# A change to a kernel

A Trainium2 kernel in Tile. Each change is traced through the code before it is run; then its result is given, and at the end why.

## The inputs

From the reference program:

~~~python
D_MODEL = 1024
BATCH = 1
SEQ = 128
DEPTH = 2
DEC_BATCH = 1
DEC_SEQ = 256
PAST_LEN = 128
GRID_W = 64
HEAD_DIM = 64
BRANCH_W = D_MODEL // 2
GLA_HEADS = 4
GLA_DV = BRANCH_W // GLA_HEADS
GLA_DK = GLA_DV // 2
GLA_LOWRANK = 16
GLA_TAU = 16.0
GLA_CHUNK = 32
SWA_Q_HEADS = BRANCH_W // HEAD_DIM
SWA_KV_HEADS = 2
SWA_GROUP = SWA_Q_HEADS // SWA_KV_HEADS
SWA_WINDOW = 128
SWA_BLOCK = 128
NA_HEADS = BRANCH_W // HEAD_DIM
NA_ROWS = 8
NA_COLS = 16
MLP_HIDDEN = 4 * D_MODEL
ROPE_BASE = 10000.0
EPS = 1e-6
Q_BLOCK = 128
SPLIT_SIZES = (
    GLA_HEADS * GLA_DK, GLA_HEADS * GLA_DK, GLA_HEADS * GLA_DV, GLA_HEADS * GLA_DV,
    GLA_LOWRANK, GLA_LOWRANK,
    SWA_Q_HEADS * HEAD_DIM, SWA_KV_HEADS * HEAD_DIM, SWA_KV_HEADS * HEAD_DIM,
    NA_HEADS * HEAD_DIM, NA_HEADS * HEAD_DIM, NA_HEADS * HEAD_DIM,
    D_MODEL, D_MODEL, D_MODEL,
)
IN_W = sum(SPLIT_SIZES)
kernel_name = "hybrid_prefix_diffusion_trunk_step"
~~~

The reference program's inputs, by name, type and shape:

~~~text
x_prompt: float32 [1, 128, 1024]
x_sample: float32 [1, 256, 1024]
state_gla: float32 [1, 2, 2, 4, 64, 128]
cache_swa_k: float32 [1, 2, 128, 2, 64]
cache_swa_v: float32 [1, 2, 128, 2, 64]
cache_na_k: float32 [1, 2, 128, 8, 64]
cache_na_v: float32 [1, 2, 128, 8, 64]
c: float32 [1, 1024]
c_ctx: float32 [1024]
w_mod: float32 [2, 1024, 6144]
b_mod: float32 [2, 6144]
norm1: float32 [2, 1024]
norm2: float32 [2, 1024]
w_in: float32 [2, 1024, 6944]
w_a2_f: float32 [2, 16, 256]
b_a_f: float32 [2, 256]
w_a2_b: float32 [2, 16, 256]
b_a_b: float32 [2, 256]
gla_onorm: float32 [2, 128]
qn_swa: float32 [2, 64]
kn_swa: float32 [2, 64]
sink_swa: float32 [2, 8]
qn_na: float32 [2, 64]
kn_na: float32 [2, 64]
rpb_na: float32 [2, 8, 15, 31]
w_pa: float32 [2, 512, 1024]
w_pb: float32 [2, 512, 1024]
w_pc: float32 [2, 512, 1024]
w_o: float32 [2, 1024, 1024]
w_fc1: float32 [2, 1024, 4096]
w_fc2: float32 [2, 4096, 1024]
~~~

## The kernel

This version passes the check below. Parts that the changes do not touch are left out, as marked.

~~~python
from contextlib import ExitStack
import numpy as np
import concourse.bass as bass
import concourse.tile as tile
from concourse import mybir
from concourse._compat import with_exitstack
F32 = mybir.dt.float32
F32R = mybir.dt.float32r
U8 = mybir.dt.uint8
I32 = mybir.dt.int32
AF = mybir.ActivationFunctionType
ALU = mybir.AluOpType
AX = mybir.AxisListType
D = 1024
KT = 8
T = 384
DEPTH = 2
HID = 4096
EPS = 1e-6
BIG = 1.0e30
LEVELS = (64, 32, 16, 8, 4, 2, 1)
OFF = dict(aq=0, ak=256, av=512, ar=1024, al=1536, bq=1568, bk=2080, bv=2208, cq=2336, ck=2848, cv=3360)
GOFF = dict(a=3872, b=4896, c=5920)
CONDS = ((0, slice(0, 128)), (1, slice(128, 384)))
_PAR = [("c", 16)]
for _l in range(DEPTH):
    _PAR += [(f"n1{_l}", 8), (f"n2{_l}", 8), (f"ba{_l}", 4), (f"on{_l}", 1), (f"qc{_l}", 1), (f"kc{_l}", 1),
             (f"bm{_l}", 48), (f"sink{_l}", 8), (f"qs{_l}", 64), (f"ks{_l}", 64), (f"kr{_l}", 64)]
PAR = {}
_o = 0
for _n, _w in _PAR:
    PAR[_n] = slice(_o, _o + _w)
    _o += _w
NPAR = _o
@with_exitstack
def trunk_kernel(ctx: ExitStack, tc: tile.TileContext, A: dict):
    nc = tc.nc
    PSUM = bass.MemoryType.PSUM
    pers = ctx.enter_context(tc.tile_pool(name="pers", bufs=1))
    wpool = ctx.enter_context(tc.tile_pool(name="wpool", bufs=3))
    small = ctx.enter_context(tc.tile_pool(name="small", bufs=4))
    npool = ctx.enter_context(tc.tile_pool(name="npool", bufs=1))
    pmm = ctx.enter_context(tc.tile_pool(name="pmm", bufs=4, space=PSUM))
    pbx = ctx.enter_context(tc.tile_pool(name="pbx", bufs=2, space=PSUM))
    dram = ctx.enter_context(tc.tile_pool(name="dram", bufs=1, space=bass.MemoryType.DRAM))
    def act(out, in_, func=AF.Copy, **kw):
        return nc.scalar.activation(out=out, in_=in_, func=func, **kw)
    def behind(later, earlier):
        tc.add_manual_dep(getattr(later, "ins", later), getattr(earlier, "ins", earlier).name,
                          mybir.DependencyInfo(mybir.DependencyClass.NoSync, mybir.DependencyReason.DATA), reason="issue order")
    def tt(out, a, b, op):
        nc.vector.tensor_tensor(out=out, in0=a, in1=b, op=op)
    def stt(out, a, s, b, op0, op1):
        nc.vector.scalar_tensor_tensor(out=out, in0=a, scalar=s, in1=b, op0=op0, op1=op1)
    def ts(out, a, s1, op0, s2=None, op1=None):
        if op1 is None:
            nc.vector.tensor_scalar(out, a, s1, None, op0=op0)
        else:
            nc.vector.tensor_scalar(out, a, s1, s2, op0=op0, op1=op1)
    def mm(out, lhsT, rhs, start=True, stop=True):
        nc.tensor.matmul(out, lhsT, rhs, start=start, stop=stop)
    def bx2(name):
        return pbx.tile([128, 2, 512], F32, tag="bx", name=name)
    def bank(t, b, shape):
        n = int(np.prod(shape[1:]))
        v = t[0:shape[0], b, 0:n]
        return v if len(shape) == 2 else v.rearrange("p (a b) -> p a b", b=shape[2])
    def bx(shape, name):
        return bank(bx2(name), 0, shape)
    def mid(ap, n):
        p, m = ap.shape
        return ap.rearrange("p (o m) -> p o m", o=1).to_broadcast([p, n, m])
    def last(ap, n):
        p, m = ap.shape
        return ap.rearrange("p (m o) -> p m o", o=1).to_broadcast([p, m, n])
    def load(name, shape, dt=F32):
        t = pers.tile(shape, dt, name=name)
        nc.sync.dma_start(out=t, in_=A[name])
        return t
    par = load("par", [128, NPAR])
    ident = load("ident", [128, 128])
    def P(n):
        return par[:, PAR[n]]
    xt = {}
    def alloc_x(ct):
        return pers.tile([128, T], F32, tag=f"x{ct}", name=f"x{ct}")
    xdram = dram.tile([D, T], F32, name="xdram")
    def load_x(ct, src):
        xt[ct] = alloc_x(ct)
        nc.sync.dma_start(out=xt[ct], in_=src[ct * 128:(ct + 1) * 128, :])
    ones = pers.tile([128, 1], F32, name="ones")
    nc.vector.memset(ones, 1.0)
    sT = pers.tile([128, KT, 32], F32, name="sT")
    nc.gpsimd.memset(sT, 0.0)
    fold = pers.tile([128, 32], F32, name="fold")
    nc.vector.tensor_reduce(out=fold, in_=ident.rearrange("p (b i) -> p i b", i=32), axis=AX.X, op=ALU.add)
    th = small.tile([128, 16], F32, tag="s16", name="th")
    act(th, P("c"), AF.Tanh, scale=0.5)
    stt(th, th, 1.0, P("c"), ALU.add, ALU.mult)
    ts(sT[:, :, 0:2], th.rearrange("p (k c) -> p k c", c=2), 0.5, ALU.mult)
    consts = {}
    def late_consts():
        consts["swam"] = load("swam", [128, 2, T])
        for name, shape in (("lvl", [128, len(LEVELS) * 32]), ("colok", [128, 64])):
            r = wpool.tile([128, 1024], F32, tag="raw", name="mraw", bufs=NRAW)[:, :shape[1]]
            nc.sync.dma_start(out=r, in_=A[name])
            consts[name] = pers.tile(shape, U8, name=name)
            nc.vector.tensor_copy(consts[name], r)
        consts["lvl"] = consts["lvl"].rearrange("p (l t) -> p l t", t=32)
        consts["rope"] = load("rope", [128, 2, 2, 64])
        consts["tb"] = []
        for i in range(2):
            t_ = pers.tile([128, 640], F32, name=f"tb{i}")
            nc.gpsimd.memset(t_, 0.0)
            nc.gpsimd.memset(t_[:, 128:512], -BIG)
            consts["tb"].append(t_)
    def rstd(ss, n, inv):
        xe = small.tile([128, 32], F32, tag="rx", name="rx", bufs=2)[:, :n]
        y = small.tile([128, 32], F32, tag="ry", name="ry", bufs=2)[:, :n]
        t = small.tile([128, 32], F32, tag="rt", name="rt", bufs=2)[:, :n]
        ts(xe, ss, inv, ALU.mult, EPS, ALU.add)
        ts(y.bitcast(I32), xe.bitcast(I32), -0.5, ALU.mult, 1597463007.0, ALU.add)
        for _ in range(3):
            tt(t, y, y, ALU.mult)
            stt(t, t, -0.5, xe, ALU.mult, ALU.mult)
            stt(y, t, 1.5, y, ALU.add, ALU.mult)
        return y
    class Unit:
        alloc = None
        pre = None
        def __init__(self, srcs, comp, split=True, needs=()):
            self.srcs, self.comp, self.split, self.needs = srcs, comp, split, needs
        def load(self):
            if self.alloc:
                self.raw = self.alloc()
            else:
                self.raw = wpool.tile([128, 1024], F32, tag="raw", name="raw", bufs=NRAW)
            for dst, src in self.srcs:
                nc.sync.dma_start(out=dst(self.raw), in_=src)
        def cut(self):
            if not self.split:
                return
            self.hi = wpool.tile([128, 1024], F32R, tag="whi", name="whi", bufs=NHI)
            self.lo = wpool.tile([128, 1024], F32R, tag="wlo", name="wlo", bufs=NHI)
            n = self.n
            act(self.hi[:, :n], self.raw[:, :n])
            tt(self.lo[:, :n], self.raw[:, :n], self.hi[:, :n], ALU.subtract)
    units = []
    def add_unit(srcs, comp, n=1024, split=True, needs=()):
        u = Unit(srcs, comp, split, needs)
        u.n = n
        units.append(u)
    modcol = [pers.tile([128, 48, 2], F32, name=f"modcol{l}") for l in range(DEPTH)]
    a1 = [pers.tile([128, KT, 2], F32, name=f"a1_{l}") for l in range(DEPTH)]
    a2 = [pers.tile([128, KT, 2], F32, name=f"a2_{l}") for l in range(DEPTH)]
    g1 = [pers.tile([128, KT, 2], F32, name=f"g1_{l}") for l in range(DEPTH)]
    mdst = {}
    def mod_cols(l, acc, n, pt, dst, bias):
        for i in range(n):
            nc.tensor.transpose(pt[:, i, :], acc[:, i * 128:(i + 1) * 128], ident)
        v = pt.rearrange("p n (j r) -> p n r j", j=4)[:, :, 0:2, :]
        nc.vector.tensor_reduce(out=dst, in_=v, axis=AX.X, op=ALU.add)
        tt(dst, dst, last(bias, 2), ALU.add)
    def mod_done(l, cc):
        if cc in (3, 9):
            d, n = (a1, f"n1{l}") if cc == 3 else (a2, f"n2{l}")
            stt(d[l], modcol[l][:, 4 * cc - 4:4 * cc + 4, :], 1.0, last(P(n), 2), ALU.add, ALU.mult)
        if cc == 5:
            ts(g1[l], modcol[l][:, 16:24, :], 0.5, ALU.mult)
    def mod_units(l, cc, alloc, tmp, raw_alloc=None):
        w = A["w_mod"][l].rearrange("(k p) n -> p k n", p=128)
        out = []
        for u in range(4):
            def comp(un, u=u):
                if u == 0:
                    mdst["acc"] = [alloc(c) for c in range(2)]
                acc = mdst["acc"]
                for i in range(2):
                    kt = 2 * u + i
                    wv = un.raw[:, i * 512:(i + 1) * 512]
                    if kt == 0:
                        ts(acc[0], wv, sT[:, 0, 0:1], ALU.mult)
                        act(acc[1], wv, AF.Copy, scale=sT[:, 0, 1:2])
                    else:
                        stt(acc[0], wv, sT[:, kt, 0:1], acc[0], ALU.mult, ALU.add)
                        act(wv, wv, AF.Copy, scale=sT[:, kt, 1:2])
                        nc.gpsimd.tensor_tensor(out=acc[1], in0=wv, in1=acc[1], op=ALU.add)
                if u == 3:
                    part = small.tile([128, 32], F32, tag="part", name="part", bufs=2)
                    for c in range(2):
                        tr = tmp()
                        nc.vector.transpose(tr, acc[c])
                        nc.vector.tensor_reduce(out=part[:, 16 * c:16 * c + 16], in_=tr.rearrange("p (b j) -> p b j", j=32),
                                                axis=AX.X, op=ALU.add)
                    pv = part.rearrange("p (c q a) -> p a q c", c=2, a=4)
                    ps = bx([128, 4, 2], "md")
                    for a in range(4):
                        mm(ps[32 * a:32 * a + 32], fold, pv[:, a])
                    c4 = slice(4 * cc, 4 * cc + 4)
                    tt(modcol[l][:, c4, :], ps, last(P(f"bm{l}")[:, c4], 2), ALU.add)
                    mod_done(l, cc)
            src = w[:, 2 * u:2 * u + 2, cc * 512:(cc + 1) * 512]
            un = Unit([(lambda r: r.rearrange("p (k n) -> p k n", k=2), src)], comp, split=False)
            un.n = 1024
            un.alloc = raw_alloc
            out.append(un)
        return out
    def mod_first(kt, raws, acc_alloc):
        w = A["w_mod"][0].rearrange("(k p) n -> p k n", p=128)
        class U:
            needs, n, pre = (), 0, None
            def load(self):
                self.raw = []
                for s_ in range(2):
                    r = raws(s_)
                    nc.sync.dma_start(out=r, in_=w[:, :, s_ * D + kt * 128:s_ * D + kt * 128 + 128])
                    self.raw.append(r)
            def cut(self):
                pass
            def comp(self, _):
                ps = mdst["first"][:, 0:2, :]
                for s_ in range(2):
                    for k in range(KT):
                        j = k % 4
                        mm(ps[32 * j:32 * j + 32, s_, :], sT[:, k, :], self.raw[s_][:, k, :], k < 4, k >= 4)
                acc = acc_alloc()[:, 0:256]
                act(acc, ps.rearrange("p s n -> p (s n)"))
                pt = mdst["first"][:, 2:4, :]
                m = modcol[0][:, 0:16, :].rearrange("p (s k) c -> p k s c", s=2)[:, kt]
                mod_cols(0, acc, 2, pt, m, P("bm0")[:, 0:16].rearrange("p (s k) -> p k s", s=2)[:, kt])
                stt(a1[0][:, kt, :], m[:, 1, :], 1.0, P("n10")[:, kt:kt + 1].to_broadcast([128, 2]), ALU.add, ALU.mult)
        return U()
    nst = {}
    def norm_acc(ct):
        sq = npool.tile([128, T], F32, tag="nsq", name="nsq", bufs=2)
        act(sq, xt[ct], AF.Square)
        if ct == 0:
            nst["acc"] = npool.tile([128, T], F32, tag="nacc", name="nacc", bufs=1)
            nc.vector.tensor_copy(nst["acc"], sq)
        elif ct < KT - 1:
            tt(nst["acc"], nst["acc"], sq, ALU.add)
        if ct < KT - 2:
            return
        src = nst["acc"] if ct == KT - 2 else sq
        ps = bx([128, 4], "nss")
        for t in range(3):
            mm(ps[:, t:t + 1], src[:, t * 128:(t + 1) * 128], ones)
        if ct == KT - 2:
            nst["ss"] = small.tile([128, 4], F32, tag="nss", name="nsum", bufs=1)
            ts(nst["ss"][:, 0:3], ps[:, 0:3], 1.0 / D, ALU.mult, EPS, ALU.add)
        else:
            nst["ps"] = ps
    hs = {}
    def norm_head():
        n = small.tile([128, 16], F32, tag="nch", name="nch", bufs=1)
        xe, y, xh, t = n[:, 0:3], n[:, 4:7], n[:, 8:11], n[:, 12:15]
        stt(xe, nst["ps"][:, 0:3], 1.0 / D, nst["ss"][:, 0:3], ALU.mult, ALU.add)
        ts(y.bitcast(I32), xe.bitcast(I32), -0.5, ALU.mult, 1597463007.0, ALU.add)
        ts(xh, xe, -0.5, ALU.mult)
        for _ in range(3):
            for c in range(3):
                c1 = slice(c, c + 1)
                stt(t[:, c1], y[:, c1], xh[:, c1], y[:, c1], ALU.mult, ALU.mult)
            stt(y, t, 1.5, y, ALU.add, ALU.mult)
        pr = bx([128, T], "nrs")
        for c in range(3):
            mm(pr[:, c * 128:(c + 1) * 128], y[:, c:c + 1].to_broadcast([128, 128]), ident)
        rs = npool.tile([128, T], F32, tag="nacc", name="nrb", bufs=1)
        act(rs, pr)
        nst["pr"], nst["rs"] = pr, rs
    def new_h():
        hs["hh"] = pers.tile([128, KT, T + 2], F32R, tag="hh", name="hh")
        hs["hl"] = pers.tile([128, KT, T + 2], F32R, tag="hl", name="hl")
    def scaled(ct, sc, sh):
        if ct == 0:
            new_h()
        hh, hl = hs["hh"], hs["hl"]
        for c, s_ in CONDS:
            act(hh[:, ct, s_], xt[ct][:, s_], AF.Copy, scale=sc[:, ct, c:c + 1])
            stt(hl[:, ct, s_], xt[ct][:, s_], sc[:, ct, c:c + 1], hh[:, ct, s_], ALU.mult, ALU.subtract)
        if ct == KT - 1:
            act(hh[:, :, T:], sh)
            tt(hl[:, :, T:], sh, hh[:, :, T:], ALU.subtract)
    def norm_kt(kt, sc, sh, halloc):
        hh, hl = hs["hh"][:, kt, :T], hs["hl"][:, kt, :T]
        u = npool.tile([128, T], F32, tag="nsq", name="nu", bufs=2)
        tt(u, xt[kt], nst["pr"] if kt == 0 else nst["rs"], ALU.mult)
        h = halloc()
        for c, s_ in CONDS:
            act(hh[:, s_], u[:, s_], AF.Identity, scale=sc[:, kt, c:c + 1], bias=sh[:, kt, c:c + 1])
            ts(h[:, s_], u[:, s_], sc[:, kt, c:c + 1], ALU.mult, sh[:, kt, c:c + 1], ALU.add)
        tt(hl, h, hh, ALU.subtract)
    tasks = []
    done = set()
    fronts = set()
    def spawn(name, gen, front=False):
        if front:
            k = 0
            while k < len(tasks) and tasks[k][0] in fronts:
                k += 1
            tasks.insert(k, (name, gen))
            fronts.add(name)
        else:
            tasks.append((name, gen))
    def step(width=None):
        for name, gen in tasks[:width or WIDTH]:
            try:
                next(gen)
            except StopIteration:
                tasks.remove((name, gen))
                done.add(name)
    def drain(names):
        n = 0
        while not all(x in done for x in names):
            step()
            n += 1
            assert n < 100000
    def run(us, rate):
        la_load, la_cut = LA
        n = len(us)
        for i in range(-la_load, n):
            if i + la_load < n:
                us[i + la_load].load()
            if 0 <= i + la_cut < n and i + la_cut >= 0:
                us[i + la_cut].cut()
            if i >= 0:
                u = us[i]
                if u.needs:
                    drain(u.needs)
                if u.pre:
                    u.pre()
                u.comp(u)
                for _ in range(int((i + 1) * rate) - int(i * rate)):
                    step()
    def feat_units(w, c0, nk, xin, evac, first_needs=(), nc_=2, n=T):
# ... lines 336 to 340 left out
        for u in range(nu):
            def comp(un, u=u):
                hh, hl = xin()
                for c in range(nc_):
                    if u == 0:
                        stt_[c] = pmm.tile([128, n], F32, tag="mm", name="mmf")
                    ps = stt_[c]
                    for i in range(kk):
                        kt = kk * u + i
                        a = i * wid + c * 128
                        wh, wl = un.hi[:, a:a + 128], un.lo[:, a:a + 128]
                        mm(ps, wh, hh(kt), kt == 0, False)
                        mm(ps, wh, hl(kt), False, False)
                        mm(ps, wl, hh(kt), False, kt == nk - 1)
                    if u == nu - 1:
                        evac(c, ps)
            src = w[u * kk * 128:(u + 1) * kk * 128, c0:c0 + wid].rearrange("(k p) n -> p k n", p=128)
            un = Unit([(lambda r: r.rearrange("p (k n) -> p k n", k=kk), src)], comp,
                      needs=first_needs if u == 0 else ())
            un.n = 1024
            out.append(un)
        return out
    def tok_units(l, pieces, evac):
# ... lines 364 to 367 left out
        for u in range(4):
            def comp(un, u=u):
                for t in range(3):
                    if u == 0:
                        stt_[t] = pmm.tile([128, 512], F32, tag="mm", name="mmt")
                    ps = stt_[t][:, :wid]
                    for i in range(2):
                        kt = 2 * u + i
                        a = hs["hh"][:, kt, t * 128:(t + 1) * 128]
                        b = hs["hl"][:, kt, t * 128:(t + 1) * 128]
                        wh, wl = un.hi[:, i * wid:(i + 1) * wid], un.lo[:, i * wid:(i + 1) * wid]
                        mm(ps, a, wh, kt == 0, False)
                        mm(ps, a, wl, False, False)
                        mm(ps, b, wh, False, kt == KT - 1)
                    if u == 3:
                        evac(t, ps)
            srcs = []
            o = 0
            for off, n in pieces:
                srcs.append((lambda r, o=o, n=n: r[:, :2 * wid].rearrange("p (k n) -> p k n", k=2)[:, :, o:o + n],
                             w[:, 2 * u:2 * u + 2, off:off + n]))
                o += n
            un = Unit(srcs, comp)
            un.n = 2 * wid
            out.append(un)
        return out
    def h_in():
        hh, hl = hs["hh"], hs["hl"]
        return (lambda k: hh[:, k, :T]), (lambda k: hl[:, k, :T])
    def z_in():
        hh, hl = hs["hh"], hs["hl"]
        return (lambda k: hh[:, k, :]), (lambda k: hl[:, k, :])
    def x_update(l, ct, ps, gate):
        for c, s in CONDS:
            stt(xt[ct][:, s], ps[:, s], gate[:, ct, c:c + 1], xt[ct][:, s], ALU.mult, ALU.add)
    def mixer(l, mp):
        M = {}
        us = []
        def mt(shape, tag, bufs, name, dt=F32):
            return mp.tile(shape, dt, tag=tag, name=name, bufs=bufs)
        def t2(name, n=512):
            return mt([128, 512], "t2", 4, name)[:, :n]
        def t3(name):
            return mt([128, 770], "t3", 6, name)
        def w25(name):
            return mt([128, 640], "w25", 4, name)
# ... lines 414 to 427 left out
        def new_oT(m):
            M["oTh" + m] = mt([128, 4, T], "oTh", 2, "oTh", F32R)
            M["oTl" + m] = mt([128, 4, T], "oTl", 2, "oTl", F32R)
        def prep():
# ... lines 432 to 438 left out
            tq = M["tq"]
            ts(M["gq"], P(f"qs{l}"), 0.125, ALU.mult)
            ts(M["gc"], P(f"qc{l}"), 0.125, ALU.mult)
            ts(M["on"], P(f"on{l}"), 0.5, ALU.mult)
            for i, (g, s) in enumerate(((P(f"qs{l}"), 0.125), (P(f"ks{l}"), 1.0))):
                gv = g.rearrange("p (a h e) -> p a h e", a=2, h=2)
                for t in range(2):
                    stt(tq[:, 2 * i, t, :], rope[:, 0, t, :], s, g, ALU.mult, ALU.mult)
                    sv = rope[:, 1, t, :].rearrange("p (a h e) -> p a h e", a=2, h=2)
                    ov = tq[:, 2 * i + 1, t, :].rearrange("p (a h e) -> p a h e", a=2, h=2)
                    for h in range(2):
                        stt(ov[:, :, h, :], sv[:, :, h, :], s, gv[:, :, 1 - h, :], ALU.mult, ALU.mult)
            yield
            ps = bx([128, 128], "pk")
            nc.tensor.transpose(ps, kctx, ident)
            act(M["kTB"][:, 384:512], ps)
            ps = bx([128, 4, 128], "pk")
            for j in range(4):
                nc.tensor.transpose(ps[:, j, :], kc2[:, j * 128:(j + 1) * 128], ident)
# ... lines 458 to 460 left out
        def b_norm():
            ss = small.tile([128, 32], F32, tag="ss", name="ss", bufs=2)
            for t in range(3):
                sq = t3("sq")[:, :640]
                act(sq, qk[t], AF.Square)
                nc.vector.tensor_reduce(out=ss[:, 10 * t:10 * t + 10], in_=sq.rearrange("p (h d) -> p h d", d=64),
                                        axis=AX.X, op=ALU.add)
                yield
            y = rstd(ss[:, 0:30], 30, 1.0 / 64)
            for t in range(3):
                a = qk[t]
                a3 = a.rearrange("p (h d) -> p h d", d=64)
                tt(a3, a3, last(y[:, 10 * t:10 * t + 10], 64), ALU.mult)
                yield
                if t == 0:
# ... lines 476 to 478 left out
                    tt(o[:, 512:].rearrange("p (h d) -> p h d", d=64), a3[:, 8:10, :], mid(P(f"ks{l}"), 2), ALU.mult)
                    nc.gpsimd.dma_start(out=A["o_swa_k"][l], in_=o[:, 512:])
                    a = o
                else:
# ... lines 483 to 507 left out
        def c_norm(zs, isk):
            ss = small.tile([128, 32], F32, tag="ss", name="ss", bufs=2)
            for t in range(3):
                sq = t2("csq")
                act(sq, zs[t], AF.Square)
                nc.vector.tensor_reduce(out=ss[:, 8 * t:8 * t + 8], in_=sq.rearrange("p (h d) -> p h d", d=64),
                                        axis=AX.X, op=ALU.add)
                yield
            y = rstd(ss[:, 0:24], 24, 1.0 / 64)
            for t in range(3):
                z = zs[t]
                z3 = z.rearrange("p (h d) -> p h d", d=64)
                tt(z3, z3, last(y[:, 8 * t:8 * t + 8], 64), ALU.mult)
                yield
                if isk and t == 0:
# ... lines 523 to 533 left out
        def attn_prompt(m):
# ... lines 535 to 542 left out
            mx = small.tile([128, 16], F32, tag="mx", name="mx", bufs=2)
# ... lines 544 to 548 left out
            dn = small.tile([128, 16], F32, tag="dn", name="dn", bufs=2)
# ... lines 550 to 576 left out
        def attn_pair(m, j):
# ... lines 578 to 594 left out
            mxs = [small.tile([128, 4], F32, tag="mx2", name="mx2") for _ in range(2)]
# ... lines 596 to 611 left out
            for h, sc, mx in zip(heads, scs, mxs):
                dn = small.tile([128, 2], F32, tag="dn2", name="dn2")
# ... lines 614 to 642 left out
        def gla_pre():
# ... lines 644 to 655 left out
            FP = mt([128, 2, 2, T], "qTB", 1, "FP")
# ... lines 657 to 674 left out
            for d in range(2):
                tt(e[d], FP[:, d], e[d], ALU.subtract)
                for p in range(2):
                    L = e[d][:, p, :]
                    F = FP[:, d, p, :]
# ... lines 680 to 689 left out
        def gla_main():
            qa, ka = M["aqk"][:, 0:2, :], M["aqk"][:, 2:4, :]
            FP = M["FP"]
# ... lines 693 to 700 left out
            As = [As5[:, i] for i in range(3)]
            def products(Q, K, t, put, c0=0, s=None):
                s = t if s is None else s
                pa = bx2("pA")
                ps = [bank(pa, hp, [128, 2, 128]) for hp in range(2)]
                for g in range(2):
                    for hp in range(2):
                        r = slice(64 * hp, 64 * hp + 64)
                        mm(ps[hp][:, g, :], K[r, g, s * 128 - c0:s * 128 - c0 + 128], Q[r, g, t * 128 - c0:t * 128 - c0 + 128])
                for hp in range(2):
                    put(hp, ps[hp])
            Ac = [mt([128, 6, 32], f"Ac{hp}", 1, "Ac") for hp in range(2)]
            def blocks(Q, K, w, x):
                pa = bx2("pA")
                ps = [bank(pa, hp, [128, 6, w]) for hp in range(2)]
                for i in range(6):
                    for hp in range(2):
                        r = slice(64 * hp, 64 * hp + 64)
                        for k in range(128 // w):
                            s0, t0 = (i // 2 * 128 + w * k_ for k_ in (k, k ^ x))
                            mm(ps[hp][w * k:w * k + w, i, :], K[r, i % 2, s0:s0 + w], Q[r, i % 2, t0:t0 + w])
                return ps
            def place(src, w, x, put):
                for hp in range(2):
                    for k in range(128 // w):
                        r, c = slice(w * k, w * k + w), w * (k ^ x)
                        put(As5[r, 0:3, hp, :, c:c + w], src[hp][r].rearrange("p (t g) w -> p t g w", g=2))
# ... lines 728 to 730 left out
            def decay(b):
                E = []
                nb = 768 // (2 * b)
                for d in range(2):
                    v = FP[:, d, :, :].rearrange("p a (n w) -> p (a n) w", w=2 * b)
                    ref = v[:, :, b - 1 + d:b + d].to_broadcast([128, nb, 2 * b])
                    dv = t3("dd")[:, :768].rearrange("p (n w) -> p n w", w=2 * b)
                    tt(dv, v, ref, ALU.subtract)
                    act(dv[:, :, 0:b], dv[:, :, 0:b], AF.Exp, scale=-1.0 / 16)
                    act(dv[:, :, b:], dv[:, :, b:], AF.Exp, scale=1.0 / 16)
                    E.append(dv)
                return E
            E = decay(LEVELS[0])
            yield
            for li, b in enumerate(LEVELS):
                Q, K = t3("Q")[:, :768], t3("K")[:, :768]
# ... lines 747 to 754 left out
                if li + 1 < len(LEVELS):
                    E = decay(LEVELS[li + 1])
# ... lines 757 to 765 left out
            E = []
# ... lines 767 to 774 left out
            Q, K = (t3("Q")[:, :512].rearrange("p (a t) -> p a t", a=2) for _ in range(2))
# ... lines 776 to 787 left out
            QS = []
            for d in range(2):
# ... lines 790 to 792 left out
                else:
                    tb_ = small.tile([128, 2], F32, tag="tots", name="tots")
# ... lines 795 to 800 left out
            KS = t3("ks")[:, :512].rearrange("p (d a t) -> p d a t", d=2, a=2)
            fb = small.tile([128, 2], F32, tag="tots", name="fb")
# ... lines 803 to 828 left out
            for t in range(3):
                po = bx([128, 4, 128], "poA")
                for h in range(4):
                    hv = slice(h * 128, (h + 1) * 128)
                    mm(po[:, h, :], As[t][:, h % 2, h // 2, :], M["vA"][:, t, hv], True, t == 0)
                    if t:
                        c = slice((t - 1) * 128, t * 128)
                        mm(po[:, h, :], Ax[t][:, h % 2, h // 2, :], M["vA"][:, 3 - t, hv], False, False)
                        mm(po[:, h, :], QS[0][:, h // 2, c], S0[:, 0, h, :], False, False)
# ... lines 838 to 841 left out
                ss = small.tile([128, 32], F32, tag="ss", name="ss", bufs=2)
                nc.vector.tensor_reduce(out=ss[:, 0:4], in_=sq3, axis=AX.X, op=ALU.add)
                y = rstd(ss[:, 0:4], 4, 1.0 / 128)
                o = t2("on")
                o3 = o.rearrange("p (h v) -> p h v", h=4)
                tt(o3, po, last(y, 128), ALU.mult)
                tt(o, o, M["sr"][t], ALU.mult)
                yield
                ps = bx([128, 4, 128], "poT")
                for h in range(4):
                    nc.tensor.transpose(ps[:, h, :], o[:, h * 128:(h + 1) * 128], ident)
                c = slice(t * 128, (t + 1) * 128)
                act(M["oThA"][:, :, c], ps, AF.Identity, scale=M["on"])
                stt(M["oTlA"][:, :, c], ps, M["on"], M["oThA"][:, :, c], ALU.mult, ALU.subtract)
                yield
        def after(names, gen):
            while not all(n in done for n in names):
                yield
            yield from gen
        N = lambda s: f"{s}.{l}"
        def ev_c0(t, ps):
# ... lines 863 to 865 left out
            if t == 0:
                nc.gpsimd.dma_start(out=A["o_swa_v"][l], in_=M["vB"][:, 0, :])
                spawn(N("prep"), prep(), front=FRONT)
            if t == 2:
# ... lines 870 to 874 left out
        def ev_cq(t, ps):
            if t == 0:
                drain([N(f"bn{i}") for i in range(3)])
            cqk[t] = w25("cq")[:, :512]
            act(cqk[t], ps)
            if t == 2:
                spawn(N("cq"), c_norm(dict(cqk), False), front=FRONT)
        def ev_ck(t, ps):
            if t == 0:
                drain([N(f"cq{i}") for i in range(3)])
            cqk[t] = w25("ck")[:, :512]
            nc.vector.tensor_copy(cqk[t], ps)
            if t == 2:
                spawn(N("ck"), c_norm(dict(cqk), True), front=FRONT)
        def ev_cv(t, ps):
            act(M["vC"][:, t, :], ps)
            if t == 0:
                nc.gpsimd.dma_start(out=A["o_na_v"][l], in_=M["vC"][:, 0, :])
            if t == 2:
                new_oT("C")
                spawn(N("aCp"), after([N("ck0")], attn_prompt("C")))
                for j in range(4):
                    spawn(N(f"aC{j}"), after([N(f"ck{i}") for i in range(3)] + [N(f"scC{i}") for i in range(j)], attn_pair("C", j)))
                spawn(N("gpre"), after([N("aBp")] + [N(f"aB{j}") for j in range(4)], gla_pre()))
        M["sr"] = {}
        def ev_ar(t, ps):
            s = t2("srt")
            act(s, ps, AF.Tanh, scale=0.5)
            M["sr"][t] = w25("sr")[:, :512]
            stt(M["sr"][t], s, 1.0, ps, ALU.add, ALU.mult)
        def ev_aqk(i, ps):
            if i == 0:
                M["aqk"] = mt([128, 4, T], "aqk", 1, "aqk")
            act(M["aqk"][:, i, :], ps, AF.Copy, scale=0.125 if i < 2 else 1.0)
        if l == 0:
            fps = {}
            for kt in range(KT):
                def comp(un, kt=kt):
                    if kt == 0:
                        for c in range(4):
                            fps[c] = pmm.tile([128, T], F32, tag="mm", name="mmf")
                        two = bx2("mmt")
                        for t in range(3):
                            fps[4 + t] = two[:, t, :] if t < 2 else mdst["pair"][:, 0, :]
                    hh, hl = hs["hh"][:, kt, :T], hs["hl"][:, kt, :T]
                    for c in range(4):
                        wh, wl = un.hi[:, c * 128:(c + 1) * 128], un.lo[:, c * 128:(c + 1) * 128]
                        mm(fps[c], wh, hh, kt == 0, False)
                        mm(fps[c], wl, hh, False, False)
                        mm(fps[c], wh, hl, False, kt == KT - 1)
                        if kt == KT - 1:
                            ev_aqk(c, fps[c])
                    for t in range(3):
                        c = slice(t * 128, (t + 1) * 128)
                        ps = fps[4 + t]
                        wh, wl = un.hi[:, 512:1024], un.lo[:, 512:1024]
                        mm(ps, hh[:, c], wh, kt == 0, False)
                        mm(ps, hh[:, c], wl, False, False)
                        mm(ps, hl[:, c], wh, False, kt == KT - 1)
                        if kt == KT - 1:
                            qk[t] = w25("qk")
                            (act if t != 1 else nc.vector.tensor_copy)(qk[t][:, 0:512], ps)
                w = A["w_in"][l][kt * 128:(kt + 1) * 128, :]
                un = Unit([(lambda r: r[:, 0:512], w[:, OFF["aq"]:OFF["aq"] + 512]),
                           (lambda r: r[:, 512:1024], w[:, OFF["bq"]:OFF["bq"] + 512])], comp)
                un.n = 1024
                un.pre = lambda kt=kt: norm_kt(kt, a1[l], modcol[l][:, 0:8, :], lambda: t3("nh")[:, :T])
                us.append(un)
        else:
            def ev_aqk_z(i, ps):
                if i == 0:
                    M["aqk"] = mt([128, 4, T], "aqk", 1, "aqk")
                o = M["aqk"][:, i, :]
                sw = small.tile([128, 2], F32, tag="sw", name="sw")
                nc.vector.tensor_copy(sw, ps[:, T:])
                tt(o, ps[:, :T], nst["rs"], ALU.mult)
                for c, s_ in CONDS:
                    ts(o[:, s_], o[:, s_], sw[:, c:c + 1], ALU.add, 0.125 if i < 2 else 1.0, ALU.mult)
            def ev_bq(t, ps):
                qk[t] = w25("qk")
                (act if t != 1 else nc.vector.tensor_copy)(qk[t][:, 0:512], ps)
            us += feat_units(A["w_in"][l], OFF["aq"], KT, z_in, ev_aqk_z, nc_=4, n=T + 2)
            bu = tok_units(l, [(OFF["bq"], 512)], ev_bq)
            for u, un in enumerate(bu):
                def pre(u=u):
                    for kt in (2 * u, 2 * u + 1):
                        norm_kt(kt, a1[l], modcol[l][:, 0:8, :], lambda: t3("nh")[:, :T])
                un.pre = pre
            us += bu
        us += tok_units(l, [(OFF["al"], 32), (OFF["bk"], 256)], ev_c0)
# ... lines 965 to 967 left out
        def ev_av(t, ps):
            act(M["vA"][:, t, :], ps)
        us += tok_units(l, [(OFF["av"], 512)], ev_av)
        def ev_ar2(t, ps):
            ev_ar(t, ps)
            if t == 2:
                spawn(N("gmain"), after([N("gpre"), N("aCp")] + [N(f"aC{j}") for j in range(4)], gla_main()))
# ... lines 975 to 979 left out
        def o_in(m):
            def f():
                hh, hl = M["oTh" + m.upper()], M["oTl" + m.upper()]
                return (lambda k: hh[:, k, :]), (lambda k: hl[:, k, :])
            return f
        def ev_gate(cp):
            def f(c, ps):
                thr[2 * cp + c] = mt([128, T], "thr", 2, "thr")
                act(thr[2 * cp + c], ps, AF.Tanh, scale=0.5)
            return f
        def ev_y(m, cp):
            def f(c, ps):
                ct = 2 * cp + c
                if m == "b":
                    merged[ct] = alloc_x(ct)
                    stt(merged[ct], thr[ct], 1.0, ps, ALU.add, ALU.mult)
                    return
                stt(thr[ct], thr[ct], 1.0, ps, ALU.add, ALU.mult)
                tt(merged[ct], merged[ct], thr[ct], ALU.add)
                if m == "a":
# ... lines 1000 to 1007 left out
        for m in "bca":
            for cp in range(4):
# ... lines 1010 to 1012 left out
                if m == "b":
                    wv = A["w_pb"][l].rearrange("(t j d) n -> t d j n", t=2, j=4)
                    yu[0].srcs = [(lambda r, h=h: r[64 * h:64 * h + 64, :].rearrange("p (k n) -> p k n", k=4),
                                   wv[h][:, :, cp * 256:(cp + 1) * 256]) for h in range(2)]
                us += yu
        def m_in():
            def g(i):
                return lambda k: mh["lo" if k < 4 else "hi"][i][:, k % 4, :]
            return g(0), g(1)
        def ev_o(cp):
            def f(c, ps):
                ct = 2 * cp + c
                x_update(l, ct, ps, g1[l])
                norm_acc(ct)
                scaled(ct, a2[l], modcol[l][:, 24:32, :])
            return f
        for cp in range(4):
            us += feat_units(A["w_o"][l], cp * 256, KT, m_in, ev_o(cp))
        return us
    def mlp(l, fp):
        h2 = {}
        us = []
        def ev1(hp):
            def f(c, ps):
                if not h2:
                    h2["h"] = fp.tile([128, 32, T], F32R, tag="h2h", name="h2h", bufs=1)
                    h2["l"] = fp.tile([128, 32, T], F32R, tag="h2l", name="h2l", bufs=1)
                i = 2 * hp + c
                r = fp.tile([128, T], F32, tag="rl", name="rl", bufs=2)
                sw = small.tile([128, 2], F32, tag="sw", name="sw")
                nc.vector.tensor_copy(sw, ps[:, T:])
                tt(r, ps[:, :T], nst["rs"], ALU.mult)
                for c_, s_ in CONDS:
                    act(r[:, s_], r[:, s_], AF.Relu, bias=sw[:, c_:c_ + 1])
                act(r, r, AF.Square)
                act(h2["h"][:, i, :], r)
                tt(h2["l"][:, i, :], r, h2["h"][:, i, :], ALU.subtract)
            return f
        def h2_in():
            return (lambda k: h2["h"][:, k, :]), (lambda k: h2["l"][:, k, :])
        def ev2(cp):
            def f(c, ps):
                ct = 2 * cp + c
                x_update(l, ct, ps, modcol[l][:, 40:48, :])
                if l == DEPTH - 1:
                    (nc.gpsimd if ct < KT - 2 else nc.scalar).dma_start(out=A["o_y"][ct * 128:(ct + 1) * 128, :], in_=xt[ct])
                else:
                    nc.gpsimd.dma_start(out=xdram[ct * 128:(ct + 1) * 128, :], in_=xt[ct])
                    norm_acc(ct)
                    scaled(ct, a1[l + 1], modcol[l + 1][:, 0:8, :])
            return f
        us += feat_units(A["w_fc1"][l], 0, KT, z_in, ev1(0), nc_=4, n=T + 2)
        us[0].pre = norm_head
        for hp in range(2, 16):
            us += feat_units(A["w_fc1"][l], hp * 256, KT, z_in, ev1(hp), n=T + 2)
# ... lines 1068 to 1070 left out
    def weave(us, extra, start, every):
        out = []
        extra = list(extra)
        n = 0
        for i, u in enumerate(us):
            out.append(u)
            while extra and i >= start + n * every:
                out.append(extra.pop(0))
                n += 1
        return out + extra
    import contextlib
    sched = tc.manual_schedule() if MANUAL else contextlib.nullcontext()
    with sched:
        for l in range(DEPTH):
            with tc.tile_pool(name=f"mix{l}", bufs=1) as mp:
                def mods(l_, ccs):
                    def acc(c):
                        return npool.tile([128, 512], F32, tag="nsq", name="macc", bufs=2)
                    def tmp():
                        return mp.tile([128, 512], F32, tag="t2", name="mtr", bufs=4)
                    return [u for cc in ccs for u in mod_units(l_, cc, acc, tmp)]
                us = mixer(l, mp)
                if l == 0:
                    n = [0]
                    def raws(s_):
                        tag, b_, w_ = (("oTh", 2, 1536), ("oTl", 2, 1536), ("kTC", 1, 2560), ("vC", 1, 2048))[(0, 1, 0, 1, 2, 3)[n[0] % 6]]
                        n[0] += 1
                        return mp.tile([128, w_], F32, tag=tag, name="mraw", bufs=b_)[:, :1024].rearrange("p (k n) -> p k n", k=KT)
                    def acc():
                        return mp.tile([128, 512], F32, tag="t2", name="macc", bufs=4)
                    first = us[:KT]
                    us = us[KT:]
                    mod = [mod_first(kt, raws, acc) for kt in range(KT)]
                    for ct in range(KT):
                        load_x(ct, A["x"])
                    mod[0].load()
                    mod[0].load = lambda: None
                    for ct in range(KT):
                        norm_acc(ct)
                    mix = mod[:MF]
                    for kt in range(KT):
                        mix += mod[kt + MF:kt + MF + 1] + [first[kt]]
                    pre0 = first[0].pre
                    def start():
                        norm_head()
                        new_h()
                        pre0()
                        late_consts()
                    first[0].pre = start
                    mdst["pair"] = bx2("md")
                    mdst["first"] = bank(mdst["pair"], 1, [128, 4, 128])
                    run(mix, 0)
                    us = weave(us, mods(0, range(4, MA)), MOD0, MODE0)
                else:
                    norm_head()
                    us = weave(us, mods(1, range(MB, MC)), MOD1, MODE1)
                run(us, RATE)
            with tc.tile_pool(name=f"mlp{l}", bufs=1) as fp:
                us = mlp(l, fp)
                ex = []
                for l_, cc in [(0, i) for i in range(MA, 12)] + [(1, i) for i in (2, 3, 0, 1, 4, 5, 6, 7, 8, 9, 10, 11)[:MB]] if l == 0 else [(1, i) for i in range(MC, 12)]:
                    ex += mod_units(l_, cc, lambda i: fp.tile([128, 512], F32, tag=f"macc{i}", name="macc", bufs=1),
                                    lambda: npool.tile([128, 512], F32, tag="nsq", name="mtr", bufs=2),
                                    lambda: fp.tile([128, 1024], F32, tag="mraw", name="mraw", bufs=2))
                us = weave(us, ex, MODS, MODM)
                run(us, 0)
MANUAL = False
RATE, WIDTH, FRONT = 1.3, 3, False
MF = 1
MA, MB, MC = 10, 6, 10
MOD0, MODE0, MOD1, MODE1, MODS, MODM = 5, 1.7, 12, 2.2, 2, 2
LA = 6, 3
NRAW = 3
NHI = 3
def _consts():
    f = np.float32
    i = np.arange(128)
    swam = np.zeros((128, 2, 384), f)
    swam[:, 0, 128:256] = np.where(i[None, :] <= i[:, None], 0, -BIG)
    swam[:, 1, 0:128] = np.where(i[None, :] >= i[:, None], 0, -BIG)
    lvl = np.zeros((128, len(LEVELS), 32), f)
    j = i[:32]
    for k, b in enumerate(LEVELS):
        lvl[:, k, :] = (i[:, None] % 32 // (2 * b) == j[None, :] // (2 * b)) & (i[:, None] // b % 2 != j[None, :] // b % 2)
    cq = i % 64
    cs = np.clip(cq - 8, 0, 48)
    ck = np.arange(64)
    colok = ((ck[None, :] >= cs[:, None]) & (ck[None, :] < cs[:, None] + 16)).astype(f)
    n = np.arange(256)
    inv = (f(10000.0) ** (-np.arange(16, dtype=f) / f(16))).astype(f)
    ar = (n // 64).astype(f)[:, None] * inv[None, :]
    ac = (n % 64).astype(f)[:, None] * inv[None, :]
    cos = np.concatenate([np.cos(ar), np.cos(ar), np.cos(ac), np.cos(ac)], 1)
    sin = np.concatenate([-np.sin(ar), np.sin(ar), -np.sin(ac), np.sin(ac)], 1)
    rope = np.stack([cos, sin]).reshape(2, 2, 128, 64).transpose(2, 0, 1, 3).astype(f)
    return dict(ident=np.eye(128, dtype=f), swam=swam, lvl=lvl.reshape(128, -1), colok=colok, rope=rope)
def _layout(inputs):
    f = np.float32
    g = {k: np.asarray(v) for k, v in inputs.items()}
    out = _consts()
    out["x"] = np.concatenate([g["x_prompt"][0], g["x_sample"][0]], 0).T
    par = np.zeros((128, NPAR), f)
    def col(v):
        return v.reshape(-1, 128).T
    par[:, PAR["c"]] = np.stack([col(g["c_ctx"]), col(g["c"][0])], -1).reshape(128, 16)
    wa2 = np.zeros((DEPTH, 32, 512), f)
    for l in range(DEPTH):
        par[:, PAR[f"n1{l}"]] = col(g["norm1"][l])
        par[:, PAR[f"n2{l}"]] = col(g["norm2"][l])
        par[:, PAR[f"ba{l}"]] = np.concatenate([col(g["b_a_f"][l]), col(g["b_a_b"][l])], 1)
        par[:, PAR[f"bm{l}"]] = col(g["b_mod"][l])
        par[:, PAR[f"on{l}"]] = g["gla_onorm"][l][:, None]
        par[:, PAR[f"qc{l}"]] = np.tile(g["qn_na"][l], 2)[:, None]
        par[:, PAR[f"kc{l}"]] = np.tile(g["kn_na"][l], 2)[:, None]
        par[:, PAR[f"sink{l}"]] = g["sink_swa"][l][None, :]
        par[:, PAR[f"qs{l}"]] = g["qn_swa"][l][None, :]
        par[:, PAR[f"ks{l}"]] = g["kn_swa"][l][None, :]
        par[:, PAR[f"kr{l}"]] = g["kn_na"][l][None, :]
        wa2[l, 0:16, 0:256] = g["w_a2_f"][l]
        wa2[l, 16:32, 256:512] = g["w_a2_b"][l]
# ... lines 1191 to 1197 left out
_OUTS = dict(o_y=(D, T), o_state=(DEPTH, 2, 4, 64, 128), o_swa_k=(DEPTH, 128, 128), o_swa_v=(DEPTH, 128, 128),
             o_na_k=(DEPTH, 128, 512), o_na_v=(DEPTH, 128, 512))
def _results(r):
    y = r["o_y"].T
    return (np.ascontiguousarray(y[None, :128]), np.ascontiguousarray(y[None, 128:]),
            r["o_state"][None],
            r["o_swa_k"].reshape(1, DEPTH, 128, 2, 64), r["o_swa_v"].reshape(1, DEPTH, 128, 2, 64),
            r["o_na_k"].reshape(1, DEPTH, 128, 8, 64), r["o_na_v"].reshape(1, DEPTH, 128, 8, 64))
def kernel(**inputs):
# ... lines 1207 to 1212 left out
    for k, a in _layout(inputs).items():
        arrays[f"in_{k}_dram"] = a
        aps[k] = nc.dram_tensor(f"in_{k}_dram", a.shape, _mybir.dt.from_np(a.dtype), kind="ExternalInput").ap()
    for k, s in _OUTS.items():
        aps[k] = nc.dram_tensor(f"out_{k}_dram", s, F32, kind="ExternalOutput").ap()
# ... lines 1218 to 1222 left out
~~~

## The check

Each version is built for the chip and then run in the instruction-level simulator with its race detector on. The run must end, and the outputs must be finite and agree with the reference within bounds. A version can fail by a data race, a semaphore race, a deadlock, NaN or inf, wrong values, a read of memory that it has not written, or a refusal by the build. The simulator fills memory that was never written with NaN and refuses most reads of bytes that still belong to an earlier tile. Tile gives a tile its slot at its first write; tiles of one tag take their slots in the order in which the code first writes them, while other ready work may be reordered; a deadlock over slots is found when the kernel is built.

## Change 1, to the kernel above

~~~diff
--- before.py
+++ after.py
@@ -167,43 +167,52 @@
             stt(d[l], modcol[l][:, 4 * cc - 4:4 * cc + 4, :], 1.0, last(P(n), 2), ALU.add, ALU.mult)
         if cc == 5:
             ts(g1[l], modcol[l][:, 16:24, :], 0.5, ALU.mult)
+    class Later:
+        needs, pre = (), None
+        def __init__(self, comp):
+            self.comp = lambda un: comp()
+        def load(self):
+            pass
+        def cut(self):
+            pass
     def mod_units(l, cc, alloc, tmp, raw_alloc=None):
         w = A["w_mod"][l].rearrange("(k p) n -> p k n", p=128)
-        out = []
+        c4 = slice(4 * cc, 4 * cc + 4)
+        out, st = [], {}
         for u in range(4):
             def comp(un, u=u):
                 if u == 0:
-                    mdst["acc"] = [alloc(c) for c in range(2)]
-                acc = mdst["acc"]
+                    st["acc"] = [alloc(c) for c in range(2)]
                 for i in range(2):
                     kt = 2 * u + i
                     wv = un.raw[:, i * 512:(i + 1) * 512]
-                    if kt == 0:
-                        ts(acc[0], wv, sT[:, 0, 0:1], ALU.mult)
-                        act(acc[1], wv, AF.Copy, scale=sT[:, 0, 1:2])
-                    else:
-                        stt(acc[0], wv, sT[:, kt, 0:1], acc[0], ALU.mult, ALU.add)
-                        act(wv, wv, AF.Copy, scale=sT[:, kt, 1:2])
-                        nc.gpsimd.tensor_tensor(out=acc[1], in0=wv, in1=acc[1], op=ALU.add)
-                if u == 3:
-                    part = small.tile([128, 32], F32, tag="part", name="part", bufs=2)
                     for c in range(2):
-                        tr = tmp()
-                        nc.vector.transpose(tr, acc[c])
-                        nc.vector.tensor_reduce(out=part[:, 16 * c:16 * c + 16], in_=tr.rearrange("p (b j) -> p b j", j=32),
-                                                axis=AX.X, op=ALU.add)
-                    pv = part.rearrange("p (c q a) -> p a q c", c=2, a=4)
-                    ps = bx([128, 4, 2], "md")
-                    for a in range(4):
-                        mm(ps[32 * a:32 * a + 32], fold, pv[:, a])
-                    c4 = slice(4 * cc, 4 * cc + 4)
-                    tt(modcol[l][:, c4, :], ps, last(P(f"bm{l}")[:, c4], 2), ALU.add)
-                    mod_done(l, cc)
+                        acc, s_ = st["acc"][c], sT[:, kt, c:c + 1]
+                        if kt == 0:
+                            ts(acc, wv, s_, ALU.mult)
+                        else:
+                            stt(acc, wv, s_, acc, ALU.mult, ALU.add)
             src = w[:, 2 * u:2 * u + 2, cc * 512:(cc + 1) * 512]
             un = Unit([(lambda r: r.rearrange("p (k n) -> p k n", k=2), src)], comp, split=False)
             un.n = 1024
             un.alloc = raw_alloc
             out.append(un)
+        def total(c):
+            if c == 0:
+                st["part"] = small.tile([128, 32], F32, tag="part", name="part", bufs=2)
+            part = st["part"]
+            tr = tmp()
+            nc.vector.transpose(tr, st["acc"][c])
+            nc.vector.tensor_reduce(out=part[:, 16 * c:16 * c + 16], in_=tr.rearrange("p (b j) -> p b j", j=32), axis=AX.X, op=ALU.add)
+            if c == 1:
+                pv = part.rearrange("p (c q a) -> p a q c", c=2, a=4)
+                ps = bx([128, 4, 2], "md")
+                for a in range(4):
+                    mm(ps[32 * a:32 * a + 32], fold, pv[:, a])
+                tt(modcol[l][:, c4, :], ps, last(P(f"bm{l}")[:, c4], 2), ALU.add)
+                mod_done(l, cc)
+        for c in range(2):
+            out.append(Later(lambda c=c: total(c)))
         return out
     def mod_first(kt, raws, acc_alloc):
         w = A["w_mod"][0].rearrange("(k p) n -> p k n", p=128)
@@ -1138,7 +1147,7 @@
 RATE, WIDTH, FRONT = 1.3, 3, False
 MF = 1
 MA, MB, MC = 10, 6, 10
-MOD0, MODE0, MOD1, MODE1, MODS, MODM = 5, 1.7, 12, 2.2, 2, 2
+MOD0, MODE0, MOD1, MODE1, MODS, MODM = 5, 1.5, 12, 2, 2, 1.25
 LA = 6, 3
 NRAW = 3
 NHI = 3
~~~

### Trace

1. The diff, hunk by hunk.
   - `class Later`: a unit with empty `load` and `cut`, `needs, pre = (), None`, and a per-instance `comp`.
   - `mod_units`: the accumulator list moves from `mdst["acc"]` to a per-call `st`. Both accumulators use `ts`/`stt` on VectorE. The ScalarE scaling in place of `wv` and the GpSimd add go. Touched: tags `nsq` (mixer) and `macc0/1` (mlp), `raw`, `mraw`.
   - The `u == 3` tail becomes `total(c)`, run by two `Later` units: tags `part`, `t2` or `nsq`, `bx`, then `modcol`, `a1`, `a2`, `g1`. Six units per `cc`, not four.
   - Constants: `MODE0` 1.7→1.5, `MODE1` 2.2→2, `MODM` 2→1.25.

2. Does `run` accept a `Later`? It calls `load()`, `cut()`, tests `u.needs` (empty) and `u.pre` (None), then calls `u.comp(u)`. The instance attribute `lambda un: comp()` takes exactly that one argument. `Later(lambda c=c: total(c))` binds c by default argument. `run` reads no `n`, `raw` or `srcs` of it. `st`, `c4`, `tmp`, `cc` and `l` are locals of one `mod_units` call, so they are not shared by two values of `cc`.

3. Operands of the new arithmetic. `ts(acc, wv, s_, ALU.mult)` at kt 0 writes acc in full (512 columns), before any `stt` reads it. `stt(acc, wv, s_, acc, ...)` has two SBUF inputs starting at partition 0 and a [128,1] fp32 pointer scalar `sT[:, kt, c:c+1]`, also at partition 0. The Trainium skill allows a per-partition [P,1] scalar on VectorE, and the quadrant-hang condition needs inputs in different quadrants. The same form already ran for acc[0]. Trips: u=0 covers kt 0,1; u=1 covers 2,3; u=3 covers 6,7; all eight K tiles once per c. The value for c=1 is the same sum as before. `wv` is now only read, so removing the in-place ACT write and the GpSimd read leaves no consumer behind; Tile generates the semaphores.

4. `total`: c=0 creates `part` and fills columns 0:16; c=1 fills 16:32 and then the four `mm` read all of it. `part` has bufs=2, and one `cc` finishes before the next begins, since `weave` pops extras in order. `ps` from `bx` is produced and consumed within one call. Each `tr` is written by the transpose and read by the next reduce.

5. Do the accumulators, which hold both `nsq` slots (bufs=2) in the mixer, overlap another `nsq` user? Other users are `norm_acc` and `norm_kt`.
   - l=0: `norm_kt` runs in `run(mix, 0)`, before the woven list. Remaining units: c0 4, three groups in left-out lines 965-967 (the evacuators `ev_cq`, `ev_ck`, `ev_cv` suggest 4 each, 12), av 4, ar 4, then 12 × (2 gate + 1 y) = 36, then w_o 8. About 68; the first `ev_o` evacuation is index 61. Extras: cc 4..9 is 36, and the last goes after 5 + 35×1.5 = 57.5, so after unit 58.
   - l=1: 4 aq + 4 bq units precede, `norm_kt` at units 4-7; extras start at 12. There are 24; the last falls at 12 + 23×2 = 58, with the first `ev_o` at about 69.
   So `norm_acc` comes after the last `total`. The l=0 margin is about three units and rests partly on left-out lines (tok_units, feat_units and the ranges named above).

6. Is each modulation column written before its first reader in the code, now that the write comes two units later?
   - Mixer l=0: `g1[0]` from cc 5 (extra 11: 5+16.5 = 21.5); `a2[0]` from cc 9 at 58; shift columns 24:32 from cc 6,7 earlier. Reader: `ev_o` at about 61. Holds.
   - Mlp l=0: 64 units (4 + 28 + 32). Extras: (0,10),(0,11),(1,2),(1,3),(1,0),(1,1),(1,4),(1,5) = 48, the last at 2 + 47×1.25 = 60.75. The first `ev2` is unit 39. `modcol[0][40:48]` comes from extra 11, at 15.75. `a1[1]` comes from extra 23, at 30.75. Columns 0:8 of l=1 come from extra 35, at 45.75, and are read as `sh` only at ct 7, unit 63.
   - Mixer l=1: cc 6..9 by unit 58; `g1[1]` from cc 5 already done in mlp 0.
   - Mlp l=1: cc 10,11, 12 extras, the last at 15.75, read at 39.

7. Can the denser mlp weave close a loop on `mraw` (bufs=2, loads six units ahead)? With 1.25 the list runs F X F X, so the X load at j waits for the X comp at j-4. In plain code order that load would block later loads on the sync queue, such as F at j+1, whose `cut` is at step j-2, after the comp at j-4. No cycle, even in plain code order. A `Later` loads nothing, so it only widens the gap.

8. Mixer `raw` (bufs=3): where X is three units before F, F's load may wait for X's comp while F's `cut` precedes that comp in the code. Is that new? With 1.7, X after unit 11, F12, X, F13 gives the same distance. X's comp needs only its own earlier load and its accumulator, so it is ready work and can go ahead of the cut.

9. Slots of `t2` (bufs=4): earlier two `tr` came in one unit; now they come in two units with task steps between. `o` in `gla_main` lives over one yield, during which one or two `tr` at most are added. Four slots cover that. The `macc0/1` tiles (bufs=1) are rewritten at the next u=0, after both `total` calls.

10. Steps per real unit rise (RATE counts every woven unit), so generators advance sooner: about 1.3×104 steps against 1.3×92 in the first mixer. Ordering between generators and units goes through `drain`, `after` and `needs`; Tile tracks the data. Most of the bodies of attn_pair, attn_prompt and gla_pre, part of prep and much of gla_main are left out, so an effect on their slots cannot be settled here.

11. Weighing: no printed line shows an unwritten read, illegal operand or slot cycle. The riskiest access is the l=0 `nsq` accumulators and `a2[0]` against `ev_o`; `while extra and i >= start + n * every` ends the extras at unit 58, before 61. What remains is the shifted stepping through hidden generators. The forecast is a pass.

Verdict before the run: it passes the check (chance of passing: 82 in 100).

### Result

The version passed the check. It also gave the right result on a Trainium2 chip.

## Why change 1 passed

A near version read memory that it had not written, or went out of bounds:

~~~text
RuntimeError: Attempt to read data for sbuf tensor a1_1_93 (id: 15) accessed memory that's uninitialized
~~~

From that version to this one:

~~~diff
--- before.py
+++ after.py
@@ -1147,6 +1147,6 @@
 RATE, WIDTH, FRONT = 1.3, 3, False
 MF = 1
-MA, MB, MC = 10, 8, 10
-MOD0, MODE0, MOD1, MODE1, MODS, MODM = 5, 1.5, 30, 2, 2, 2
+MA, MB, MC = 10, 6, 10
+MOD0, MODE0, MOD1, MODE1, MODS, MODM = 5, 1.5, 12, 2, 2, 1.25
 LA = 6, 3
 NRAW = 3
~~~

The weakest point is code order, because Tile can only order a read after a write that the code traces earlier. `a1[1]` is written only in `mod_done` at `cc in (3, 9)`, reached from the second `Later` of cc 3. It is first read by `scaled(ct, a1[l + 1], ...)` in `ev2`, in the mlp of layer 0.

There the extras run (0,10), (0,11), (1,2), (1,3), six units each, so the write is in extra 23. `weave` places it once `i >= start + n * every`. With `MODM` 1.25 that is 2 + 23×1.25 = 30.75, so after unit 31. The fc1 part is 4 + 28 = 32 units and an fc2 group is 8, so the first `ev2` is in unit 39 (group sizes inferred, as `feat_units` and the fc2 loop are partly left out). The write is traced eight units ahead.

The near version has `MODM` 2: 2 + 46 = 48, after unit 39. Its message names `a1_1` as uninitialized; of the readers of `a1[1]` in the printed code, only that `scaled` call is traced before the write, since `norm_kt` of layer 1 comes after the whole mlp of layer 0. The other differences, `MB` and `MOD1`, do not move extra 23. Before the change a cc had four units, so spacing 2 placed the write at 2 + 15×2 = 32.

The deciding rule comes from the code and the message.

The trace in hindsight. The forecast was right. Step 6 decided it: it put `a1[1]` at 30.75 against the first `ev2` at unit 39. The recount agrees for that and for the 57.5, 58, 45.75, 60.75 and 15.75 of steps 5 and 6. Step 11 named the layer-0 `a2[0]` margin (58 against 61) as riskiest; the near run shows the break at `a1[1]` instead, where the margin is eight units. Step 5 and the counts in step 6 rested partly on left-out lines; steps 9 and 10 left slot use by hidden generators open. The pass settles those doubts for this version.

To carry over. When an interleaved work list gains units per item, recompute at which main unit each item's last unit lands under the new spacing, and compare it with the first unit that reads its result.
